# A change to a kernel

A Trainium2 kernel in raw Bass for eight cores. Each change is traced through the code before it is run; then its result is given, and at the end why.

## The inputs

From the reference program:

~~~python
D_MODEL = 1024
BATCH = 16
SEQ = 2048
DEPTH = 1
N_MOD = 9
D_FF = 2816
EPS = 1e-6
ATT_GROUPS = ((128, 1), (512, 4), (2048, 16))
ATT_HEADS_PER_GROUP = 4
ATT_HEADS = ATT_HEADS_PER_GROUP * len(ATT_GROUPS)
ATT_HEAD_DIM = 64
ATT_WIDTH = ATT_HEADS * ATT_HEAD_DIM
ATT_OUT_WIDTH = ATT_HEADS_PER_GROUP * ATT_HEAD_DIM
ALIBI_MAX = 8.0
GLA_HEADS = 4
GLA_KEY_DIM = D_MODEL // 2
GLA_VAL_DIM = D_MODEL
GLA_DK = GLA_KEY_DIM // GLA_HEADS
GLA_DV = GLA_VAL_DIM // GLA_HEADS
GLA_GATE_RANK = 16
GLA_TAU = 16.0
GLA_CHUNK = 64
IN_SPLITS = (ATT_WIDTH, ATT_WIDTH, ATT_WIDTH, GLA_KEY_DIM, GLA_KEY_DIM, GLA_VAL_DIM, GLA_VAL_DIM, GLA_GATE_RANK, D_MODEL, D_MODEL)
IN_WIDTH = sum(IN_SPLITS)
kernel_name = 'hybrid_dilated_attn_gla_macaron_adaln'
def setup_inputs(seed: int = 0) -> dict:
    key = jax.random.key(seed)
    ks = jax.random.split(key, 22)
    f32 = jnp.float32
    def nrm(k, shape, fan_in, scale=1.0):
        return jax.random.normal(k, shape, f32) * (scale * fan_in ** -0.5)
    def gain(k, shape):
        return 1.0 + 0.05 * jax.random.normal(k, shape, f32)
    return {
        'x': jax.random.normal(ks[0], (BATCH, SEQ, D_MODEL), f32),
        'c': jax.random.normal(ks[1], (BATCH, D_MODEL), f32),
        'w_mod': nrm(ks[2], (DEPTH, D_MODEL, N_MOD * D_MODEL), D_MODEL, 0.2),
        'b_mod': 0.01 * jax.random.normal(ks[3], (DEPTH, N_MOD * D_MODEL), f32),
        'g_ffn1': gain(ks[4], (DEPTH, D_MODEL)),
        'ffn1_w1': nrm(ks[5], (DEPTH, D_MODEL, D_FF), D_MODEL),
        'ffn1_w3': nrm(ks[6], (DEPTH, D_MODEL, D_FF), D_MODEL),
        'ffn1_w2': nrm(ks[7], (DEPTH, D_FF, D_MODEL), D_FF),
        'g_mix': gain(ks[8], (DEPTH, D_MODEL)),
        'w_in': nrm(ks[9], (DEPTH, D_MODEL, IN_WIDTH), D_MODEL),
        'q_norm_g': gain(ks[10], (DEPTH, ATT_HEAD_DIM)),
        'k_norm_g': gain(ks[11], (DEPTH, ATT_HEAD_DIM)),
        'gla_gate_up': nrm(ks[12], (DEPTH, GLA_GATE_RANK, GLA_KEY_DIM), GLA_GATE_RANK),
        'gla_gate_bias': 0.1 * jax.random.normal(ks[13], (DEPTH, GLA_KEY_DIM), f32),
        'gla_out_norm_g': gain(ks[14], (DEPTH, GLA_DV)),
        'w_branch_att': nrm(ks[15], (DEPTH, ATT_OUT_WIDTH, D_MODEL), ATT_OUT_WIDTH),
        'w_branch_gla': nrm(ks[16], (DEPTH, GLA_VAL_DIM, D_MODEL), GLA_VAL_DIM),
        'w_out': nrm(ks[17], (DEPTH, D_MODEL, D_MODEL), D_MODEL),
        'g_ffn2': gain(ks[18], (DEPTH, D_MODEL)),
        'ffn2_w1': nrm(ks[19], (DEPTH, D_MODEL, D_FF), D_MODEL),
        'ffn2_w3': nrm(ks[20], (DEPTH, D_MODEL, D_FF), D_MODEL),
        'ffn2_w2': nrm(ks[21], (DEPTH, D_FF, D_MODEL), D_FF),
    }
~~~

## The kernel

This version passes the check below. Parts that the changes do not touch are left out, as marked.

~~~python
import math
from contextlib import ExitStack
import numpy as np
import concourse.bass as bass
import concourse.mybir as mybir
from concourse.bass_utils import run_bass_kernel_spmd
F32 = mybir.dt.float32
BF16 = mybir.dt.bfloat16
AF = mybir.ActivationFunctionType
ALU = mybir.AluOpType
P = 128
S = 2048
D = 1024
DC = 8
NTS = 4
TS = 512
FF = 2816
NB = 2
EPS = 1e-6
DIL = (1, 4, 16)
OFF_AQ, OFF_AK, OFF_AV = 0, 768, 1536
OFF_GQ, OFF_GK, OFF_GV, OFF_GR, OFF_GD, OFF_GA, OFF_GG = 2304, 2816, 3328, 4352, 5376, 5392, 6416
IN_W = 7440
SLOPES = [2.0 ** (-8.0 * (i + 1) / 12.0) for i in range(12)]
C_ID, C_STEP, C_CAUS = 0, 128, 512
C_TOT = 640
ROUNDS = ((0, 8), (8, 8), (16, 6))
STAGES = tuple((ch, gi) for ch in range(2) for gi in (2, 1, 0))
NSTG = 2
NWB = 4
FINAL = [False]
class Signal:
    def __init__(self, sem, table):
        self.sem, self.table, self.n = sem, table, 0
    def add(self, *key):
        self.n += 1
        self.table[key] = self.n
        return self.sem
    def same(self, *key):
        self.table[key] = self.n
    def __call__(self, *key):
        return self.sem, self.table[key] if FINAL[0] else 1
class Landing:
    def __init__(self, sem, table):
        self.sem, self.table, self.n = sem, table, 0
    def add(self, *key):
        self.n += 16
        self.table[key] = self.n
        return self.sem
    def __call__(self, *key):
        return self.sem, self.table[key] if FINAL[0] else 16
class Waiter:
    def __init__(self, eng):
        self.eng, self.seen = eng, {}
    def wait_ge(self, sem, n):
        if n > 0 and self.seen.get(sem.name, 0) < n:
            self.seen[sem.name] = n
            self.eng.wait_ge(sem, n)
class Psum:
    def __init__(self, psum, psum16, rings, drained, where):
        self.f32, self.bf16, self.rings, self.drained = psum, psum16, rings, drained
        self.turn = {k: 0 for k in rings}
        self.holder = {}
        self.where = where
    def take(self, *key, ring=None):
        ring = self.rings[ring or key[0]]
        group = ring[1]
        bank = ring[0][self.turn.setdefault(group, 0) % len(ring[0])]
        self.turn[group] += 1
        old = self.holder.get(bank)
        self.holder[bank] = key
        self.where[key] = bank
        gone = self.drained[old[0]](*old[1:]) if old else (None, 0)
        return self.at(*key), gone
    def at(self, *key):
        b = self.where.get(key, 0)
        return self.f32[:, b * TS:(b + 1) * TS]
    def at16(self, *key):
        b = self.where.get(key, 0)
        return self.bf16[:, b * 2 * TS:(b + 1) * 2 * TS]
class Weights:
    def __init__(self, plan):
        self.plan = plan
        self.order, self.index, self.last = [], {}, {}
    def ask(self, key, kind):
        if key not in self.index:
            self.index[key] = len(self.order)
            self.order.append((key, kind))
        return self.plan["slot"][key] if FINAL[0] else 0
    def done(self, key, job, n):
        self.last[key] = (job, n)
    def settle(self, first):
        slot, before, cast_at, load_at = {}, {}, [], []
        holder, i, floor = {}, 0, 0
        for k, (key, kind) in enumerate(self.order):
            if kind == "wb":
                slot[key] = i % NWB
                place = ("wb", i % NWB)
                i += 1
            else:
                slot[key] = key[-1]
                place = ("w2", key[-1])
            old = holder.get(place)
            holder[place] = key
            before[key] = self.last[old][0] if old else ("mod", 4 + slot[key])
            if kind == "w2" and key[1] == 2 and key[3] == 0:
                before[key] = ("wo", key[2], 1, 1, 7)
            floor = max(floor, self.last[old][1] + 1 if old else first[0])
            cast_at.append(floor)
            load_at.append(max(cast_at[k - NSTG] if k >= NSTG else 0, first[min(k // 2, 2)]))
        self.plan.update(slot=slot, before=before, cast_at=cast_at, load_at=load_at, order=self.order)
def uses(dil, n, nn=1):
    if dil == 16:
        return list(range(NTS))
    if dil == 4:
        return list(range(n, n + nn))
    return sorted(set((n + i) // 4 for i in range(nn)))
def toks(dil, r, n, cnt=P):
    st0 = r + dil * P * n
    return slice(st0, st0 + dil * (cnt - 1) + 1, dil)
def steps_of(gi):
    dil = DIL[gi]
    nb = S // dil // P
    if nb == 1:
        return [[(r0 + a, 0, 1, a * P) for a in range(4)] for r0 in range(0, dil, 4)]
    return [[(r, n, 2, 0), (r, n + 1, 1 if n + 2 == nb else 2, 256)] for r in range(dil) for n in range(0, nb, 2)]
def timetable():
    T = []
    MM = 0.2156
    def at(t, *unit):
        T.append((t, len(T), unit))
    clock = [0.0]
    def pe(d, *unit):
        at(clock[0], *unit)
        clock[0] += d
    def norm_units(l, b, tt, t, uset_at=0):
        at(t + 0.8, "nsq", l, b, tt)
        at(t + 2.4, "nmul", l, b, tt)
        at(t + 6.5, "turn", l, b, tt)
        if tt % 4 == 3:
            at(uset_at + 7.2 if uset_at else t + 7.2, "uset", l, b, tt // 4)
# ... lines 142 to 146 left out
        def back(n=1):
            for _ in range(n):
                if bg:
                    u_ = bg.pop(0)
                    if u_[0] == "mod":
                        at(clock[0] + 0.3, "mset", u_[1])
                    pe(0.45 if u_[0] == "mod" else 0.1, *u_)
# ... lines 154 to 192 left out
    def attention(b):
        def dense(st):
            out = []
            for quarters in ((0, 1, 2), (3,)):
                for nm in "qk":
                    for ts in quarters:
                        out.append(("qk", b, st, nm, ts))
            for vq in range(4):
                out.append(("v", b, st, vq))
            return out
        t0 = clock[0]
        at(t0, "ones", b)
        for st in range(-1, 6):
            n = 0 if st < 0 else len(steps_of(STAGES[st][1]))
            dn = dense(st + 1) if st < 5 else [("gd", b, ts) for ts in range(NTS)] + gla_dense(b, 0)
            core = n * 2.9
            length = (22.9 if st < 5 else 9.0) + core
            length = max(length, n * 3.9)
            for i, un in enumerate(dn):
                t = t0 + (i + 0.3) * length / len(dn)
                at(t, *un)
                if un[0] == "qk":
                    at(t + 3.2, "sum", *un[1:])
            if b == 0 and 0 <= st < 4:
                for i in range(3):
                    t = t0 + (i + 0.5) * length / 3
                    at(t, "mod", 24 + 3 * st + i)
                    at(t + 0.05, "mset", 24 + 3 * st + i)
            if b == 0 and st == 4:
                at(t0 + 5, "modA", 2)
                at(t0 + 5, "modG", 2)
            if st == 5:
                gates(b, 0, t0 + 2.3 * length / len(dn))
            if n:
                for m in range(n):
                    t = t0 + (m + 0.2) * length / n
                    at(t, "sc", b, st, m)
                    at(t + 0.9, "ex", b, st, m)
                    at(t + 4.6, "pv", b, st, m)
            if st in (2, 5):
                for ts in range(NTS):
                    at(t0 + length + 4.2 + 0.1 * ts, "afin", b, st // 3, ts)
            t0 += length
        clock[0] = t0
    def gla_dense(b, s):
        return [("gq", b, s), ("gk", b, s), ("gv", b, s, 0), ("gv", b, s, 1)]
    def gates(b, s, t):
        at(t, "gt", b, s)
        at(t + 3.6, "gt2", b, s)
    def gla(b):
        t0 = clock[0]
        L = 10.2
        for s in range(16):
            if s < 15:
                dn = gla_dense(b, s + 1)
                gates(b, s + 1, t0 - (2.6 if s else 0.5))
                if s == 0:
                    dn = dn[2:] + dn[:2]
            else:
                dn = [("gr", b, 0, ts, dv) for ts in range(2) for dv in range(2)]
            for i, un in enumerate(dn):
                at(t0 + 1.5 + i * L / 5, *un)
            at(t0 + 0.1, "c1", b, s)
            at(t0 + 3.3, "c2", b, s, 0)
            at(t0 + 4.9, "c2", b, s, 1)
            at(t0 + 6.2, "c3", b, s, 0)
            at(t0 + 8.1, "c3", b, s, 1)
            at(t0 + 9.0, "c3n", b, s)
            at(t0 + 12.5, "c4", b, s)
            t0 += L
        rest = [("gr", b, hh, ts, dv) for hh in range(4) for ts in range(NTS) for dv in range(2)][4:]
        for un in rest:
            at(t0, *un)
            t0 += 1.75
        clock[0] = t0
    def merge(b):
        for th in range(2):
            for dp in range(4):
                for j in range(2):
                    for t2 in range(2):
                        pe(10 * MM, "ma", b, th, dp, j, t2)
                for j in range(2):
                    for t2 in range(2):
                        pe(16 * MM, "mb", b, th, dp, j, t2)
# ... lines 277 to 288 left out
        t0 = -36 + 3.8 * t if t < 8 else 32 + 4 * (t - 8)
# ... lines 290 to 302 left out
    T.sort(key=lambda x: (x[0], x[1]))
    return [x[2] for x in T]
def emit(nc, first):
    def din(name, shape):
        return nc.dram_tensor(name, list(shape), F32, kind="ExternalInput").ap()
# ... lines 308 to 325 left out
    y = nc.dram_tensor("y", [NB, S, D], F32, kind="ExternalOutput").ap()
    U = timetable()
# ... lines 328 to 332 left out
    def sb(name, shape, dt):
        return es.enter_context(nc.sbuf_tensor(name, list(shape), dt))
    with es:
        h = sb("h", [P, 16, D], F32)
        u = sb("u", [P, DC, S], BF16)
        KB = 512
        arena = sb("arena", [P, 56 * KB], BF16)
        stg = [sb(f"stg{i}", [P, 2048], F32) for i in range(NSTG)]
        wbs = [sb(f"wb{i}", [P, 2048], BF16) for i in range(NWB)]
        xs = [sb(f"xs{i}", [P, D], BF16) for i in range(4)]
        t32 = [sb(f"t32_{i}", [P, TS], F32) for i in range(4)]
        t16 = [sb(f"t16_{i}", [P, TS], BF16) for i in range(4)]
# ... lines 345 to 360 left out
        psum = es.enter_context(nc.psum_tensor("ps", [P, 8 * TS], F32))
# ... lines 362 to 366 left out
        ev = {n: Signal(es.enter_context(nc.semaphore(f"s_{n}")), tables.setdefault(n, {})) for n in names}
        landed = {n: Landing(es.enter_context(nc.semaphore(f"d_{n}")), tables.setdefault("d" + n, {}))
# ... lines 369 to 384 left out
        ALL = (0, 1, 2, 3, 4, 5, 6, 7)
        LO, HI = (0, 1, 2, 3), (4, 5, 6, 7)
# ... lines 387 to 393 left out
        ps = Psum(psum, psum16, rings, drained, first.setdefault("banks", {}))
        wt = Weights(first.setdefault("plan", {}))
# ... lines 396 to 400 left out
        oss = tiny[:, 16:24].rearrange("p (a c) -> p a c", a=2)
# ... lines 402 to 411 left out
        ident = t32[2][:, 0:P]
        def ar(k0, k1):
            return arena[:, k0 * KB:k1 * KB]
        gbuf = ar(0, 32).rearrange("p (f t) -> p f t", f=8)
        w2buf = ar(32, 48).rearrange("p (f d) -> p f d", f=8)
        acc = ar(0, 16).bitcast(F32).rearrange("p (j t) -> p j t", j=2)
        va = [ar(16 + 6 * i, 22 + 6 * i).rearrange("p (b f) -> p b f", b=16) for i in range(2)]
# ... lines 419 to 424 left out
        gv = [ar(36 + 2 * i, 38 + 2 * i).rearrange("p (c f) -> p c f", c=4) for i in range(2)]
        Sbf = ar(40, 43).rearrange("p (c f) -> p c f", c=6)
        T_ = [ar(43 + i, 44 + i).bitcast(F32) for i in range(2)]
        kt = ar(45, 46).rearrange("p (c f) -> p c f", c=4)
        on = ar(46, 48).rearrange("p (c f) -> p c f", c=4)
        am = [sc[:, i, :].rearrange("p (c f) -> p c f", c=4) for i in range(2)]
        merged = ar(32, 48).rearrange("p (c t) -> p c t", c=8)
        flat = [u[:, 2 * i:2 * i + 2, :].rearrange("p c t -> p (c t)").bitcast(F32) for i in range(4)]
        flat += [ar(8 * i, 8 * i + 8).bitcast(F32) for i in range(3)] + [None]
        flat += [ar(24 + 8 * i, 32 + 8 * i).bitcast(F32) for i in range(4)]
        pstage = [[z.rearrange("p (a b) -> p a b", a=DC)] if z is not None else
                  [g_[:].rearrange("p (a b) -> p a b", a=4) for g_ in gsh] for z in flat]
        pwb = [wbs[t % NWB][:].rearrange("p (a b) -> p a b", a=DC) for t in range(8)]
        pwb += [ar(16 + 4 * (t % 2), 20 + 4 * (t % 2)).rearrange("p (a b) -> p a b", a=DC) for t in range(8, 12)]
        def view(w, c0, ncol):
            return w.rearrange("(kc p) f -> p kc f", p=P)[:, :, c0:c0 + ncol]
        def gdt(ts):
            pb = 32 * (ts % 3)
            return gd[pb:pb + 16, (TS if ts == 3 else 0):(TS if ts == 3 else 0) + TS]
        def earlier(unit, n):
            i = ordinal[unit] - n
            return series[unit[0]][i][1:] if i >= 0 else None
        def sources(key):
            kind = key[0]
            if kind in ("w1", "w3"):
                l, f = key[1], key[3]
                return [(view(ffn_w[l][0 if kind == "w1" else 1], f * P, 256), DC, 256)]
            if kind == "w2":
                l, r, i = key[1], key[3], key[4]
                f0 = ROUNDS[r][0]
                return [(ffn_w[l][2].rearrange("(fc p) d -> p fc d", p=P)[:, f0 + 2 * i:f0 + 2 * i + 2, :], 2, D)]
            if kind == "wmod":
                return [(view(w_mod, key[1] * 256, 256), DC, 256)]
            if kind == "qk":
                ch, gi, off = key[2], key[3], OFF_AQ if key[4] == "q" else OFF_AK
                return [(view(w_in, off + gi * 256 + ch * P, P), DC, P)]
            if kind == "wv":
                return [(view(w_in, OFF_AV + key[3] * 256 + key[2] * P, P), DC, P)]
            if kind == "wgd":
                return [(view(w_in, OFF_GD, 16), DC, 16)]
            if kind == "wgqk":
                return [(view(w_in, OFF_GQ + key[2] * P, P), DC, P), (view(w_in, OFF_GK + key[2] * P, P), DC, P)]
            if kind == "wgv":
                return [(view(w_in, OFF_GV + key[2] * 256, 256), DC, 256)]
            if kind == "wgr":
                return [(view(w_in, OFF_GR + key[2] * 256, 256), DC, 256)]
            if kind == "wga":
                return [(view(w_in, OFF_GA + key[3] * 256, 256), DC, 256)]
            if kind == "wgg":
                return [(view(w_in, OFF_GG + key[3] * 256, 256), DC, 256)]
            if kind == "wba":
                return [(w_branch_att.rearrange("(kc p) d -> p kc d", p=P)[:, :, key[3] * 256:key[3] * 256 + 256], 2, 256)]
            if kind == "wbg":
                return [(view(w_branch_gla, key[3] * 256, 256), DC, 256)]
            if kind == "wo":
                dh, half = key[3], key[4]
                return [(w_out.rearrange("(kc p) d -> p kc d", p=P)[:, half * 4:half * 4 + 4, dh * 512:dh * 512 + 512], 4, 512)]
        def weight(key):
            j = wt.ask(key, "wb")
            o, parts = 0, []
            for (_, a, b_) in sources(key):
                parts.append(wbs[j][:, o:o + a * b_].rearrange("p (a b) -> p a b", a=a))
                o += a * b_
            return parts
        def row_buf(l, b):
            return gsh[(3 * b + l) % 2]
        @block.tensor
        def _(eng):
            q = Waiter(eng)
            def mm(out, lhsT, rhs, start, stop):
                return eng.matmul(out=out, lhsT=lhsT, rhs=rhs, start=start, stop=stop)
            def uready(l, b, ts):
                for i in range(4):
                    q.wait_ge(*(ev["uact"] if i % 2 == 0 else ev["udve"])(l, b, ts, i))
            def dense(job, wv, cols, ts, ring=None):
                out, gone = ps.take(*job, ring=ring)
                q.wait_ge(*gone)
                for kc in range(DC):
                    r = mm(out, wv[:, kc, cols], u[:, kc, ts * TS:(ts + 1) * TS], kc == 0, kc == DC - 1)
                r.then_inc(ev["ps"].add(*job), 1)
            def modmm(t, wv):
                out, gone = ps.take("mod", t, ring="mod" if t < 24 else "qk")
                q.wait_ge(*gone)
                for j in range(2):
                    for kc in range(DC):
                        r = mm(out[:, j * 2:j * 2 + 2], wv[:, kc, j * P:(j + 1) * P], cact[:, kc, :], kc == 0, kc == DC - 1)
                r.then_inc(ev["ps"].add("mod", t), 1)
            for n, un in enumerate(U):
                kind, k = un[0], un[1:]
# ... lines 514 to 523 left out
                elif kind == "mod":
                    t = k[0]
                    wv, = weight(("wmod", t))
                    q.wait_ge(*ev["cast"]("wmod", t))
                    modmm(t, wv)
                    wt.done(("wmod", t), ("mod", t), n)
# ... lines 530 to 590 left out
                elif kind == "sum":
# ... lines 592 to 594 left out
                    q.wait_ge(*ev["sq"](*k))
                    mm(out, bd_bf[:], sc[:, ordinal[un] % 2, :], True, True).then_inc(ev["ps"].add("sum", *k), 1)
                elif kind == "v":
                    b, st, vq = k
# ... lines 599 to 614 left out
                elif kind == "sc":
# ... lines 616 to 624 left out
                    for ts in range(NTS):
                        q.wait_ge(*ev["qkn"](b, st, "q", ts))
                        q.wait_ge(*ev["qkn"](b, st, "k", ts))
                    for idx, (r0, n0, nq, o) in enumerate(un_):
                        for hh in range(2):
                            prt = slice(hh * 64, hh * 64 + 64)
                            r = mm(outs[hh][:, o:o + nq * P], kb[st % 2][prt, toks(dil, r0, n0)],
                                   qb[st % 2][prt, toks(dil, r0, n0, nq * P)], True, True)
                            if idx == len(un_) - 1:
                                r.then_inc(ev["ps"].add("sc", b, st, m, hh), 1)
                elif kind == "pv":
                    b, st, m = k
                    ch, gi = STAGES[st]
                    dil = DIL[gi]
                    nb = S // dil // P
                    q.wait_ge(*ev["ones"](b))
                    un_ = steps_of(gi)[m]
                    for idx, (r0, n0, nq, o) in enumerate(un_):
                        tb = r0 * nb + n0
                        q.wait_ge(*(ev["vact"] if (tb // 4) % 2 == 0 else ev["vdve"])(b, st, tb // 4))
                        for hh in range(2):
                            q.wait_ge(*ev["ex"](b, st, m, hh))
                            e = t16[(m % 2) * 2 + hh]
                            for c_ in range(nq):
                                qb_ = tb + c_
                                job = ("pv", b, st, qb_ // 4, hh)
                                new = qb_ % 4 == 0 and (c_ == 1 or n0 == 0)
                                if new:
                                    _, gone = ps.take(*job)
                                    q.wait_ge(*gone)
                                out = ps.at(*job)
                                r = mm(out[:, (qb_ % 4) * P:(qb_ % 4) * P + P], va[st % 2][:, tb, hh * 64:hh * 64 + P],
                                       e[:, o + c_ * P:o + (c_ + 1) * P], new, tb % 4 == 3 and c_ == 0)
                                full = tb % 4 == 3 and c_ == 0
                                if full:
                                    r.then_inc(ev["ps"].add(*job), 1)
                    if full:
                        ev["ps"].same("pvm", b, st, m)
                    else:
                        r.then_inc(ev["ps"].add("pvm", b, st, m), 1)
                elif kind == "gd":
                    b, ts = k
                    wv, = weight(("wgd", b))
                    q.wait_ge(*ev["cast"]("wgd", b))
                    out, gone = ps.take("gd", b, ts)
                    q.wait_ge(*gone)
                    pb = 32 * (ts % 3)
                    for kc in range(DC):
                        r = mm(out[pb:pb + 16, :], wv[:, kc, :], u[:, kc, ts * TS:(ts + 1) * TS], kc == 0, kc == DC - 1)
                    r.then_inc(ev["ps"].add("gd", b, ts), 1)
                    wt.done(("wgd", b), ("gd", b, ts), n)
                elif kind == "gt":
                    b, s = k
                    hh, ts = s // 4, s % 4
# ... lines 679 to 681 left out
                    pb = 32 * (ts % 3)
                    mm(out, gup[pb:pb + 16, hh * P:(hh + 1) * P], gdt(ts), True, True).then_inc(ev["ps"].add("gt", *k), 1)
                elif kind in ("gq", "gk"):
                    b, s = k
# ... lines 686 to 734 left out
                elif kind == "c3":
# ... lines 736 to 741 left out
                    for j in range(2):
# ... lines 743 to 746 left out
                        if cc > 0:
                            q.wait_ge(*ev["S"](b, s if c4 else s - 1, (c4 - 1) % 4))
                            r = mm(o, qd[p][:, c4 * P:c4 * P + P], Sbf[:, (cc - 1) % 6, :], False, True)
                    r.then_inc(ev["ps"].add("c3", *k), 1)
                elif kind == "c4":
                    b, s = k
# ... lines 753 to 755 left out
                    for c4 in range(4):
                        q.wait_ge(*ev["on"](b, s, c4))
                    for dv in range(2):
                        for c4 in range(4):
# ... lines 760 to 821 left out
        def _(eng):
            q = Waiter(eng)
            def act(out, in_, func, bias=0.0, scale=1.0, accum_out=None):
                return eng.activation(out=out, in_=in_, func=func, bias=bias, scale=scale, accum_out=accum_out)
            def pro(out, in_):
                eng.dma_start(out=out, in_=in_).then_inc(landed["pro"].add("end"), 16)
            for un in U:
                kind, k = un[0], un[1:]
                if kind == "pro":
# ... lines 831 to 844 left out
                    q.wait_ge(*ev["smallT"]())
                    act(cact[:], cT.rearrange("p b n -> p n b"), AF.Silu).then_inc(ev["cact"].add(), 1)
                elif kind == "mod" and k[0] < 12 and k[0] % 2 == 1:
                    t = k[0]
                    if t >= 4:
                        q.wait_ge(*ev["ps"]("mod", t - (2 if t >= 10 else NWB)))
                    q.wait_ge(*landed[f"a{t}"]())
                    for i, src in enumerate(pstage[t]):
# ... lines 853 to 855 left out
                elif kind == "nsq":
# ... lines 857 to 867 left out
                    q.wait_ge(*ev["setup"]())
                    act(xs[kk][:], h[:, tt, :], AF.Square, accum_out=ssq[:, kk:kk + 1]).then_inc(ev["nsq"].add(*k), 1)
                    q.wait_ge(*ev["nsq"](*k))
                    act(rl[:, kk:kk + 1], ssq[:, kk:kk + 1], AF.Ln, kst[:, 0:1], 1.0 / D).then_inc(ev["nln"].add(*k), 1)
                    q.wait_ge(*ev["nln"](*k))
                    act(rr[:, kk:kk + 1], rl[:, kk:kk + 1], AF.Exp, scale=-0.5).then_inc(ev["nrr"].add(*k), 1)
                elif kind == "uset":
                    l, b, g = k
                    q.wait_ge(*ev["ps"]("turn", l, b, 4 * g + 3))
                    q.wait_ge(*ev["modA"](l))
                    for i in (0, 2):
                        for dc in (2 * i, 2 * i + 1):
# ... lines 880 to 882 left out
                elif kind == "ab":
# ... lines 884 to 886 left out
                    q.wait_ge(*ev["ps"]("a", *k))
                    act(t16[ordinal[un] % 4][:], ps.at("a", *k), AF.Silu).then_inc(ev["silu"].add(*k), 1)
                elif kind == "qk":
                    old = earlier(un, 2)
                    if old:
                        q.wait_ge(*ev["ps"]("sum", *old))
                    q.wait_ge(*ev["ps"]("qk", *k))
                    act(sc[:, ordinal[un] % 2, :], ps.at("qk", *k), AF.Square).then_inc(ev["sq"].add(*k), 1)
                elif kind == "sum":
                    r32 = t32[2 + ordinal[un] % 2]
# ... lines 897 to 899 left out
                    q.wait_ge(*ev["ps"]("sum", *k))
                    act(r32[:], ps.at("sum", *k), AF.Ln, kst[:, 0:1], 1.0 / 64).then_inc(ev["rln"].add(*k), 1)
                    q.wait_ge(*ev["rln"](*k))
                    act(r32[:], r32[:], AF.Exp, scale=-0.5).then_inc(ev["rstd"].add(*k), 1)
                elif kind == "v":
                    b, st, vq = k
# ... lines 906 to 909 left out
                elif kind == "ex":
# ... lines 911 to 914 left out
                    if old:
                        q.wait_ge(*ev["ps"]("pvm", *old))
                    for hh in range(2):
                        q.wait_ge(*ev["bias"](b, st, m, hh))
                        act(t16[(m % 2) * 2 + hh][:, 0:w_], t32[hh][:, 0:w_], AF.Exp).then_inc(ev["ex"].add(b, st, m, hh), 1)
                elif kind == "afin":
                    b, c_, ts = k
# ... lines 922 to 926 left out
                    for hh in range(2):
                        q.wait_ge(*ev["drain"](b, 3 * c_ + 2, 3, hh))
                    act(r_[0:64, :], acc[64:128, 0, sl], AF.Ln)
                    act(r_[64:128, :], acc[0:64, 1, sl], AF.Ln).then_inc(ev["aln"].add(*k), 1)
                    q.wait_ge(*ev["aln"](*k))
                    act(r_, r_, AF.Exp, scale=-1.0).then_inc(ev["aexp"].add(*k), 1)
                elif kind == "gd":
                    b, ts = k
# ... lines 935 to 937 left out
                elif kind == "gt":
# ... lines 939 to 945 left out
                    q.wait_ge(*ev["ps"]("gt", b, s))
                    act(et[:], ps.at("gt", b, s), AF.Exp, negb[:, s // 4:s // 4 + 1], -1.0).then_inc(ev["g1"].add(b, s), 1)
                    q.wait_ge(*ev["g1"](b, s))
                    act(et[:], et[:], AF.Ln, kst[:, 1:2]).then_inc(ev["g2"].add(b, s), 1)
                elif kind == "gt2":
                    b, s = k
                    et, bt = t32[2 - 2 * (s % 2)], t32[3 - 2 * (s % 2)]
                    q.wait_ge(*ev["scan"](b, s))
                    if s >= 2:
                        q.wait_ge(*ev["T"](b, s - 2, 0))
                    act(ebl[:, s % 3, :], bt[:, 127:512:128], AF.Exp, scale=-1.0 / 16).then_inc(ev["g4"].add(b, s), 1)
                    act(et[:], bt[:], AF.Exp, kst[:, 2:3], -1.0 / 16).then_inc(ev["g3"].add(b, s), 1)
                    q.wait_ge(*ev["g4"](b, s))
                    q.wait_ge(*ev["g3"](b, s))
                    act(bt[:], bt[:], AF.Exp, scale=1.0 / 16).then_inc(ev["g5"].add(b, s), 1)
                elif kind == "gv":
                    b, s, half = k
# ... lines 963 to 965 left out
                            ev["gva"].add(*k), 1)
                elif kind == "c1":
                    q.wait_ge(*ev["ps"]("c1t", *k))
                    eng.copy(out=kt, in_=ps.at16("c1t", *k)[:, 0:TS].rearrange("p (c f) -> p c f", c=4)).then_inc(ev["kt"].add(*k), 1)
                elif kind == "c2":
                    b, s, i = k
                    for c4 in (2 * i, 2 * i + 1):
                        cc = (s % 4) * 4 + c4
                        if cc < 15:
                            q.wait_ge(*ev["T"](b, s, "chunk", c4))
                            act(Sbf[:, cc % 6, :], T_[cc % 2], AF.Copy, scale=ebl[:, s % 3, c4:c4 + 1]).then_inc(
                                ev["S"].add(b, s, c4), 1)
                elif kind == "c3":
                    b, s, i = k
                    p = s % 2
                    if s:
                        q.wait_ge(*ev["ps"]("c4", b, s - 1))
                    q.wait_ge(*ev["ps"]("c3", *k))
                    for j in range(2):
                        c4 = 2 * i + j
                        r = act(on[:, c4, :], ps.at("c3", *k)[:, j * 256:j * 256 + 256], AF.Square, accum_out=oss[:, p, c4:c4 + 1])
                    r.then_inc(ev["s3"].add(*k), 1)
                elif kind == "c3n":
                    b, s = k
                    p = s % 2
                    q.wait_ge(*ev["s3"](b, s, 1))
                    act(orr[:, p, :], oss[:, p, :], AF.Ln, kst[:, 0:1], 1.0 / 256).then_inc(ev["on3l"].add(*k), 1)
                    q.wait_ge(*ev["on3l"](*k))
                    act(orr[:, p, :], orr[:, p, :], AF.Exp, scale=-0.5).then_inc(ev["on3"].add(*k), 1)
                elif kind == "c4":
                    b, s = k
                    if s % 2 == 0:
                        q.wait_ge(*ev["afin"](b, 1, 3, 1))
                        q.wait_ge(*ev["ps"]("c4", b, s))
                        eng.copy(out=ogla[:, (s // 4) * 2:(s // 4) * 2 + 2, (s % 4) * TS:(s % 4 + 1) * TS],
                                 in_=ps.at16("c4", b, s).rearrange("p (a t) -> p a t", a=2)).then_inc(ev["c4a"].add(b, s), 1)
                elif kind == "gr":
# ... lines 1003 to 1005 left out
                    q.wait_ge(*ev["ps"]("gr", *k))
                    act(t32[2 + ordinal[un] % 2][:], ps.at("gr", *k), AF.Silu).then_inc(ev["sg"].add(*k), 1)
                elif kind in ("ma", "mb"):
                    i = ordinal[un]
# ... lines 1010 to 1015 left out
                    job = "ga" if kind == "ma" else "gg"
                    q.wait_ge(*ev["ps"](job, *k))
                    act(t32[i % 2][:], ps.at(job, *k), AF.Tanh, scale=0.5).then_inc(ev["th"].add("a" if kind == "ma" else "b", *k), 1)
        @block.vector
        def _(eng):
            q = Waiter(eng)
            def tt_(out, in0, in1, op):
                return eng.tensor_tensor(out=out, in0=in0, in1=in1, op=op)
            def ts_(out, in0, s1, s2, op0, op1=None):
                if op1 is None:
                    return eng.tensor_scalar(out=out, in0=in0, scalar1=s1, scalar2=None, op0=op0)
                return eng.tensor_scalar(out=out, in0=in0, scalar1=s1, scalar2=s2, op0=op0, op1=op1)
            def stt(out, in0, s, in1, op0, op1):
                return eng.scalar_tensor_tensor(out=out, in0=in0, scalar=s, in1=in1, op0=op0, op1=op1)
            def modset(t):
                q.wait_ge(*ev["ps"]("mod", t))
                for b in range(NB):
                    r = tt_(modT[:, 2 * t:2 * t + 2, b], ps.at("mod", t)[:, b:4:2], bmodT[:, 2 * t:2 * t + 2], ALU.add)
                r.then_inc(ev["mod"].add(t), 1)
            def modA(l):
                q.wait_ge(*ev["mod"](12 * l + 7))
                for b in range(NB):
                    r = stt(Amod[:, l, :, b], modT[:, l * 24 + 8:l * 24 + 16, b], 1.0, gT[:, l, :], ALU.add, ALU.mult)
                r.then_inc(ev["modA"].add(l), 1)
            for un in U:
                kind, k = un[0], un[1:]
# ... lines 1042 to 1062 left out
                elif kind == "mod":
                    t = k[0]
                    if t < 12 and t % 2 == 0:
                        if t >= 4:
                            q.wait_ge(*ev["ps"]("mod", t - (2 if t >= 10 else NWB)))
                        q.wait_ge(*landed[f"a{t}"]())
                        eng.tensor_copy(out=pwb[t], in_=pstage[t][0]).then_inc(ev["pst0d"].add(t), 1)
# ... lines 1070 to 1073 left out
                elif kind == "modG":
                    l, = k
                    q.wait_ge(*ev["mod"](12 * l + 11))
                    for b in range(NB):
                        r = ts_(Gmod[:, l, :, b], modT[:, l * 24 + 16:l * 24 + 24, b], 1.0, 0.5, ALU.add, ALU.mult)
                    r.then_inc(ev["modG"].add(l), 1)
                elif kind == "rows":
                    l, b = k
                    q.wait_ge(*ev["modG"](l))
                    for half in range(2):
                        tt_(t32[half][:].rearrange("p (a j) -> p a j", a=4), ident_bf[:].unsqueeze(1).to_broadcast([P, 4, P]),
# ... lines 1085 to 1099 left out
                elif kind == "uset":
                    l, b, g = k
                    q.wait_ge(*ev["ps"]("turn", l, b, 4 * g + 3))
                    q.wait_ge(*ev["modA"](l))
                    for i in (1, 3):
                        for dc in (2 * i, 2 * i + 1):
# ... lines 1106 to 1108 left out
                elif kind == "ab":
# ... lines 1110 to 1112 left out
                    q.wait_ge(*ev["ps"]("b", *k))
                    tt_(gbuf[:, f - f0, ts * TS:(ts + 1) * TS], ps.at("b", *k), t16[ordinal[un] % 4][:], ALU.mult).then_inc(
                        ev["g"].add(*k), 1)
                elif kind == "o":
# ... lines 1117 to 1134 left out
                elif kind == "ex":
# ... lines 1136 to 1141 left out
                    for hh in range(2):
# ... lines 1143 to 1153 left out
                        q.wait_ge(*ev["ps"]("sc", b, st, m, hh))
                        stt(tv, sv, -SLOPES[gi * 4 + ch * 2 + hh] * DIL[gi], sp, ALU.mult, ALU.add).then_inc(
                            ev["bias"].add(b, st, m, hh), 1)
                elif kind == "pv":
# ... lines 1158 to 1162 left out
                    if tb % 4 == 3:
                        g = tb // 4
                        for hh in range(2):
# ... lines 1166 to 1170 left out
                            else:
                                av = acc[:, hh, :].rearrange("p (i c) -> p c i", c=16)[:, g * 4:g * 4 + 4, :]
                                pv_ = pv_.rearrange("p (a i) -> p a i", a=4)
                            q.wait_ge(*ev["ps"]("pv", b, st, g, hh))
                            if st == 3:
                                q.wait_ge(*ev["afin"](b, 0, 3, 1))
# ... lines 1177 to 1183 left out
                elif kind == "afin":
# ... lines 1185 to 1188 left out
                    for hh in range(2):
                        pr = slice(hh * 64, hh * 64 + 64)
                        tt_(oatt[pr, c_, sl], acc[pr, hh, sl], r_[pr, :], ALU.mult).then_inc(ev["afin"].add(*k, hh), 1)
                elif kind == "gt":
                    b, s = k
# ... lines 1194 to 1229 left out
                            s2, c2_ = (s, c4 - 2) if c4 >= 2 else (s - 1, c4 + 2)
                            q.wait_ge(*ev["S"](b, s2, c2_))
                        elif s:
                            q.wait_ge(*ev["S"](b, s - 1, 2))
                        if cc == 0:
                            r = eng.tensor_copy(out=T_[0], in_=pu)
                        else:
                            q.wait_ge(*ev["g4"](b, s0))
                            q.wait_ge(*ev["T"](b, s0, "chunk", c0))
                            r = stt(T_[cc % 2], T_[1 - cc % 2], ebl[:, s0 % 3, c0:c0 + 1], pu, ALU.mult, ALU.add)
                        r.then_inc(ev["T"].add(b, s, "chunk", c4), 1)
                    ev["T"].same(b, s, i)
                elif kind == "c3n":
                    b, s = k
                    q.wait_ge(*ev["on3"](*k))
                    for c4 in range(4):
                        ts_(on[:, c4, :], ps.at("c3", b, s, c4 // 2)[:, (c4 % 2) * 256:(c4 % 2) * 256 + 256],
                            orr[:, s % 2, c4:c4 + 1], None, ALU.mult).then_inc(ev["on"].add(b, s, c4), 1)
                elif kind == "c4":
                    b, s = k
                    if s % 2 == 1:
                        q.wait_ge(*ev["ps"]("c4", b, s))
                        eng.tensor_copy(out=ogla[:, (s // 4) * 2:(s // 4) * 2 + 2, (s % 4) * TS:(s % 4 + 1) * TS],
                                        in_=ps.at16("c4", b, s).rearrange("p (a t) -> p a t", a=2)).then_inc(ev["c4d"].add(b, s), 1)
                elif kind == "gr":
                    b, hh, ts, dv = k
                    s = 4 * hh + ts
                    og = ogla[:, hh * 2 + dv, ts * TS:(ts + 1) * TS]
                    q.wait_ge(*(ev["c4d"] if s % 2 else ev["c4a"])(b, s))
                    q.wait_ge(*ev["sg"](*k))
                    stt(og, t32[2 + ordinal[un] % 2][:], gno[:, dv:dv + 1], og, ALU.mult, ALU.mult).then_inc(ev["og"].add(*k), 1)
# ... lines 1261 to 1281 left out
        def _(eng):
# ... lines 1283 to 1285 left out
            for n, un in enumerate(U):
                while done < len(plan["order"]) and plan["cast_at"][done] <= n:
                    key, to = plan["order"][done]
                    size = sum(a * b_ for (_, a, b_) in sources(key))
                    st = stg[done % NSTG][:, 0:size]
                    q.wait_ge(*landed[f"stg{done % NSTG}"](key))
                    q.wait_ge(*ev["ps"](*plan["before"][key]))
                    if key[0] == "w2":
                        l, b, r_, i = key[1:]
                        q.wait_ge(*ev["rows"](l, b, 1))
                        r = eng.tensor_tensor(out=w2buf[:, 2 * i:2 * i + 2, :], in0=st.rearrange("p (a b) -> p a b", a=2),
                                              in1=row_buf(l, b)[:].unsqueeze(1).to_broadcast([P, 2, D]), op=ALU.mult)
                    elif key[0] == "wo":
                        b, th, dh, half = key[1:]
                        q.wait_ge(*ev["rows"](1, b, 1))
                        r = eng.tensor_tensor(
                            out=wbs[plan["slot"][key]][:].rearrange("p (a b) -> p a b", a=4), in0=st.rearrange("p (a b) -> p a b", a=4),
                            in1=row_buf(1, b)[:, dh * TS:(dh + 1) * TS].unsqueeze(1).to_broadcast([P, 4, TS]), op=ALU.mult)
                    else:
                        r = eng.tensor_copy(out=wbs[plan["slot"][key]][:, 0:size], in_=st)
                    r.then_inc(ev["cast"].add(*key), 1)
                    done += 1
                if un[0] == "ones":
                    b, = un[1:]
                    q.wait_ge(*ev["ps"]("o", 0, b, 2, 15, 1))
                    eng.memset(va[0][:, :, 64:128], 1.0)
                    eng.memset(va[1][:, :, 64:128], 1.0).then_inc(ev["ones"].add(b), 1)
        @block.sync
        def _(eng):
            q = Waiter(eng)
            plan = wt.plan
            done = 0
            for n, un in enumerate(U):
                while done < len(plan["order"]) and plan["load_at"][done] <= n:
                    key, _ = plan["order"][done]
                    if done >= NSTG:
                        q.wait_ge(*ev["cast"](*plan["order"][done - NSTG][0]))
                    o = 0
                    for (src, a, b_) in sources(key):
# ... lines 1325 to 1348 left out
def build_nc():
    first = {}
    for final in (False, True):
        FINAL[0] = final
        nc = bass.Bass("TRN2", target_bir_lowering=False, dynamic_dma_scratch_size=1024)
        emit(nc, first)
    return nc
def make_consts():
# ... lines 1357 to 1360 left out
    BIG = 1.0e4
# ... lines 1362 to 1368 left out
_NC_CACHE = {}
def _run(inputs, ncores=8):
    key = ncores
    if key not in _NC_CACHE:
# ... lines 1373 to 1397 left out
def kernel(**inputs):
    res = _run(inputs)
    return np.concatenate([np.asarray(r["y"], dtype=np.float32) for r in res.results], axis=0)
~~~

## The check

Each version is built for the chip and then run in the instruction-level simulator with its race detector on. The run must end, and the outputs must be finite and agree with the reference within bounds. A version can fail by a data race, a semaphore race, a deadlock, NaN or inf, wrong values, a read of memory that it has not written, or a refusal by the build. The simulator fills memory that was never written with NaN and refuses most reads of bytes that still belong to an earlier tile.

## Change 1, to the kernel above

~~~diff
--- before.py
+++ after.py
@@ -97,12 +97,17 @@
                 slot[key] = i % NWB
                 place = ("wb", i % NWB)
                 i += 1
+            elif kind == "wm":
+                slot[key] = key[1] % 2
+                place = ("wm", key[1] % 2)
             else:
                 slot[key] = key[-1]
                 place = ("w2", key[-1])
             old = holder.get(place)
             holder[place] = key
             before[key] = self.last[old][0] if old else ("mod", 4 + slot[key])
+            if kind == "wm" and not old:
+                before[key] = ("pvm", 0, 5, 7)
             if kind == "w2" and key[1] == 2 and key[3] == 0:
                 before[key] = ("wo", key[2], 1, 1, 7)
             floor = max(floor, self.last[old][1] + 1 if old else first[0])
@@ -213,14 +218,6 @@
                 at(t, *un)
                 if un[0] == "qk":
                     at(t + 3.2, "sum", *un[1:])
-            if b == 0 and 0 <= st < 4:
-                for i in range(3):
-                    t = t0 + (i + 0.5) * length / 3
-                    at(t, "mod", 24 + 3 * st + i)
-                    at(t + 0.05, "mset", 24 + 3 * st + i)
-            if b == 0 and st == 4:
-                at(t0 + 5, "modA", 2)
-                at(t0 + 5, "modG", 2)
             if st == 5:
                 gates(b, 0, t0 + 2.3 * length / len(dn))
             if n:
@@ -252,13 +249,19 @@
                 dn = [("gr", b, 0, ts, dv) for ts in range(2) for dv in range(2)]
             for i, un in enumerate(dn):
                 at(t0 + 1.5 + i * L / 5, *un)
+            if b == 0 and 1 <= s < 13:
+                at(t0 + 3.0, "mod", 23 + s)
+                at(t0 + 3.05, "mset", 23 + s)
+            if b == 0 and s == 13:
+                at(t0 + 3.0, "modA", 2)
+                at(t0 + 3.0, "modG", 2)
             at(t0 + 0.1, "c1", b, s)
             at(t0 + 3.3, "c2", b, s, 0)
             at(t0 + 4.9, "c2", b, s, 1)
             at(t0 + 6.2, "c3", b, s, 0)
             at(t0 + 8.1, "c3", b, s, 1)
             at(t0 + 9.0, "c3n", b, s)
-            at(t0 + 12.5, "c4", b, s)
+            at(t0 + 16.0, "c4", b, s)
             t0 += L
         rest = [("gr", b, hh, ts, dv) for hh in range(4) for ts in range(NTS) for dv in range(2)][4:]
         for un in rest:
@@ -438,6 +441,7 @@
         pwb += [ar(16 + 4 * (t % 2), 20 + 4 * (t % 2)).rearrange("p (a b) -> p a b", a=DC) for t in range(8, 12)]
         def view(w, c0, ncol):
             return w.rearrange("(kc p) f -> p kc f", p=P)[:, :, c0:c0 + ncol]
+        wm = [ar(24 + 4 * i, 28 + 4 * i) for i in range(2)]
         def gdt(ts):
             pb = 32 * (ts % 3)
             return gd[pb:pb + 16, (TS if ts == 3 else 0):(TS if ts == 3 else 0) + TS]
@@ -480,6 +484,9 @@
                 dh, half = key[3], key[4]
                 return [(w_out.rearrange("(kc p) d -> p kc d", p=P)[:, half * 4:half * 4 + 4, dh * 512:dh * 512 + 512], 4, 512)]
         def weight(key):
+            if key[0] == "wmod" and key[1] >= 24:
+                j = wt.ask(key, "wm")
+                return [wm[j].rearrange("p (a b) -> p a b", a=DC)]
             j = wt.ask(key, "wb")
             o, parts = 0, []
             for (_, a, b_) in sources(key):
@@ -638,29 +645,32 @@
                     dil = DIL[gi]
                     nb = S // dil // P
                     q.wait_ge(*ev["ones"](b))
-                    un_ = steps_of(gi)[m]
-                    for idx, (r0, n0, nq, o) in enumerate(un_):
+                    def values(tb, hh, e, qb_, new, full):
+                        job = ("pv", b, st, qb_ // 4, hh)
+                        if new:
+                            _, gone = ps.take(*job)
+                            q.wait_ge(*gone)
+                        r = mm(ps.at(*job)[:, (qb_ % 4) * P:(qb_ % 4) * P + P], va[st % 2][:, tb, hh * 64:hh * 64 + P], e, new, full)
+                        if full:
+                            r.then_inc(ev["ps"].add(*job), 1)
+                        return r
+                    cross = gi == 0 and m % 2 == 0 and m > 0
+                    if cross:
+                        for hh in range(2):
+                            r = values(2 * m - 1, hh, t16[2 + hh][:, 384:512], 2 * m, True, False)
+                        r.then_inc(ev["ps"].add("pvm", b, st, m - 1), 1)
+                    for (r0, n0, nq, o) in steps_of(gi)[m]:
                         tb = r0 * nb + n0
                         q.wait_ge(*(ev["vact"] if (tb // 4) % 2 == 0 else ev["vdve"])(b, st, tb // 4))
                         for hh in range(2):
                             q.wait_ge(*ev["ex"](b, st, m, hh))
                             e = t16[(m % 2) * 2 + hh]
-                            for c_ in range(nq):
-                                qb_ = tb + c_
-                                job = ("pv", b, st, qb_ // 4, hh)
-                                new = qb_ % 4 == 0 and (c_ == 1 or n0 == 0)
-                                if new:
-                                    _, gone = ps.take(*job)
-                                    q.wait_ge(*gone)
-                                out = ps.at(*job)
-                                r = mm(out[:, (qb_ % 4) * P:(qb_ % 4) * P + P], va[st % 2][:, tb, hh * 64:hh * 64 + P],
-                                       e[:, o + c_ * P:o + (c_ + 1) * P], new, tb % 4 == 3 and c_ == 0)
-                                full = tb % 4 == 3 and c_ == 0
-                                if full:
-                                    r.then_inc(ev["ps"].add(*job), 1)
-                    if full:
+                            r = values(tb, hh, e[:, o:o + P], tb, n0 == 0 and tb % 4 == 0, tb % 4 == 3)
+                            if nq == 2 and tb % 4 != 3:
+                                r = values(tb, hh, e[:, o + P:o + 2 * P], tb + 1, False, False)
+                    if tb % 4 == 3 and nq == 1:
                         ev["ps"].same("pvm", b, st, m)
-                    else:
+                    elif tb % 4 != 3:
                         r.then_inc(ev["ps"].add("pvm", b, st, m), 1)
                 elif kind == "gd":
                     b, ts = k
@@ -978,12 +988,10 @@
                 elif kind == "c3":
                     b, s, i = k
                     p = s % 2
-                    if s:
-                        q.wait_ge(*ev["ps"]("c4", b, s - 1))
                     q.wait_ge(*ev["ps"]("c3", *k))
                     for j in range(2):
                         c4 = 2 * i + j
-                        r = act(on[:, c4, :], ps.at("c3", *k)[:, j * 256:j * 256 + 256], AF.Square, accum_out=oss[:, p, c4:c4 + 1])
+                        r = act(t16[c4][:, 0:256], ps.at("c3", *k)[:, j * 256:j * 256 + 256], AF.Square, accum_out=oss[:, p, c4:c4 + 1])
                     r.then_inc(ev["s3"].add(*k), 1)
                 elif kind == "c3n":
                     b, s = k
@@ -1242,6 +1250,8 @@
                 elif kind == "c3n":
                     b, s = k
                     q.wait_ge(*ev["on3"](*k))
+                    if s:
+                        q.wait_ge(*ev["ps"]("c4", b, s - 1))
                     for c4 in range(4):
                         ts_(on[:, c4, :], ps.at("c3", b, s, c4 // 2)[:, (c4 % 2) * 256:(c4 % 2) * 256 + 256],
                             orr[:, s % 2, c4:c4 + 1], None, ALU.mult).then_inc(ev["on"].add(b, s, c4), 1)
@@ -1302,7 +1312,8 @@
                             out=wbs[plan["slot"][key]][:].rearrange("p (a b) -> p a b", a=4), in0=st.rearrange("p (a b) -> p a b", a=4),
                             in1=row_buf(1, b)[:, dh * TS:(dh + 1) * TS].unsqueeze(1).to_broadcast([P, 4, TS]), op=ALU.mult)
                     else:
-                        r = eng.tensor_copy(out=wbs[plan["slot"][key]][:, 0:size], in_=st)
+                        to = wm if key[0] == "wmod" and key[1] >= 24 else wbs
+                        r = eng.tensor_copy(out=to[plan["slot"][key]][:, 0:size], in_=st)
                     r.then_inc(ev["cast"].add(*key), 1)
                     done += 1
                 if un[0] == "ones":
~~~

### Trace

1. Hunks in order.
   - `settle` gains a kind "wm" with places `("wm", t % 2)`; a first user waits for `("pvm", 0, 5, 7)`.
   - Attention loses the `mod`/`mset` units 24..35 and `modA`/`modG` 2.
   - `gla` gains them at s = 1..12 and s = 13, and `c4` moves from +12.5 to +16.0.
   - `wm` is two views, `ar(24,28)` and `ar(28,32)`, each 2048 bf16.
   - `weight` returns them for t >= 24.
   - `pv` is rewritten, with a deferred `cross` product.
   - ACT `c3` writes `t16[c4][:, 0:256]` instead of `on`, and loses its wait on c4(s-1).
   - DVE `c3n` gains that wait.
   - The GpSimd cast picks `wm` or `wbs`.

2. Unit counts. `23 + s` for s = 1..12 gives t = 24..35, all twelve. `modA(2)` waits mod 31 and `modG(2)` waits mod 35; both sit at s = 13, after `mset` 35 at s = 12. Consumers of layer 2 wait on `ev["modA"]` or `ev["modG"]`. The printed `rows` writes `t32[half]`, which the gates occupy during GLA. Its exact place for layer 2 is left out.

3. Weight plan. Keys 24 and 25 have no `old`, so `before` is pvm(0,5,7); key 26 gets `("mod", 24)`, and so on to key 35, which gets `("mod", 33)`. Can the in-order GpSimd block on a wait that needs a later cast? The order list follows PE's asks. pvm(0,5,7) comes at 0.9*length + 4.6 in stage 5, about +1.4 into GLA, while mod 24 is asked at s = 1, about +13. Every key needed before pvm(0,5,7) therefore precedes key 24. `floor` never passes a key's own use, because the old user is an earlier unit. No cycle. The "wb" counter `i` skips wm keys, so `wbs` slots stay consistent with `before`.

4. Names and shapes: `to` is overwritten after unpacking and not needed again; `wm[j]` is a 2048-column AP, `size` is 8*256 = 2048, and the rearrange to 8 x 256 matches `modmm`. GpSimd writes SBUF only. No new space is used.

5. Who owns arena 24..32 before the cast? `va[1]` is `ar(22,28)`, read by `pv` in odd stages, stage 5 last. pvm(0,5,7) equals the count of the last full matmul, and the Trainium skill's tensor-engine page says that MATMULs complete in program order, so all reads of `va[1]` are done. Q and K buffers (definitions left out) are read by `sc` units earlier on the same queue. Could `r_` of `afin` lie there? Its definition is left out, and it runs at +4.2 of GLA; that stays a residual risk.

6. Who owns 24..32 after? `ogla` has 8 rows of 2048 bf16, 32 units, and ACT waits for `afin` before writing it, which suggests it starts over `acc` at unit 0. Then head 3 (rows 6, 7) is units 24..32, first written by c4 at s = 12. Does that hit a live weight? mod 35 is at t0(12)+3.0 and c4(12) at t0(12)+16.0; ACT waits `ev["ps"]("c4", b, s)`, a later PE increment than mod 35's. s = 13 on DVE waits likewise. The order is closed by that wait. A later `gbuf` write on DVE follows `mset` 35 there, which waited PE's last matmul.

7. `pv`, gi = 0 (nb = 16, 8 steps). m = 0: tb 0 is new; it writes blocks 0 and 1; tb 1 writes 1 and 2; pvm(0) is incremented. m = 1: tb 2 writes 2 and 3; tb 3 writes 3 as full and increments `pv`; nq = 2 with tb%4 == 3, so neither `same` nor `add` runs. m = 2: `cross` reads `t16[2+hh][:, 384:512]`, which is m = 1's second block at o = 256, and starts block 4; then pvm(1) is incremented. m = 4 and 6 do the same with tb 7 and 11. m = 7: tb 15, nq = 1, `same`. Every m gets its pvm key.

8. Accumulation there: the cross write for block 4 carries start, the tb 4 write to block 4 does not and adds; block 5 finds clear bits and overwrites. This matches the PSUM page's rule that the first matmul clears the whole bank's bits. For gi = 1, m odd ends at tb%4 == 3 with nq = 1, m even increments. For gi = 2, four tb per step with start at a = 0 only. All sums are the same set of products as before.

9. Does delaying pvm(1) create a deadlock? ACT `ex` for m = 3 waits pvm(1), incremented in pv(2) at t2+4.6. In stage 5 steps are about 4.02 apart, so that is t3+0.58, before ex(3) at t3+0.9; in stage 2 the gap is about 5.8, safer still. DVE drains group 0 in its pv(1) unit, before the cross take in pv(2). `t16[2+hh]` is overwritten by m = 3 only after pvm(1). Closed.

10. `t16` in `c3`. Is PE still reading exponentials there at s = 0? ACT waits `ps("c3", ...)` at +6.2, behind pv(5,7) at +1.4 on PE's queue. ACT rewriting `t16[c4]` at s+1 follows its own wait on `s3(b,s,1)` in `c3n`. The output is bf16 in SBUF, 256 columns in and out.

11. The removed ACT wait also protected `orr[:, p]`, which DVE reads two s earlier. Now: PE's c4(s-1) sits at t0(s)+5.8, before c3(s,0) at +6.2, and it waits `on(s-1)` from DVE. So ACT's wait on ps c3(s) implies DVE's reads through s-1 are done.
   `on` itself is now written by DVE alone, after `ps("c4", b, s-1)`; that unit precedes c3n(s) at +9.0. For s = 0, `on3` chains back through `s3` to PE. `Sbf` slot reuse (cc-6, read at the latest by c3(s-1,1)) is behind ACT's wait on that c3.

12. Shifted `c4` and PSUM rings: c4(s-1) now follows c2(s), which drains within its own unit; its order against c3 is unchanged. `mod` at +3.0 drains by `mset` at +3.05. The ring table is left out, but each printed drain is at its own unit or shortly after. `gr` for s = 15 comes near the end of `rest`, past c4(15) at +16.

13. Weighing: no fault follows from the printed lines. The riskiest access is the GpSimd write of `wm` over `va[1]` and the region `ogla` later takes; `before[key] = ("pvm", 0, 5, 7)` closes its start and the c4 wait on `ps` closes its end. If a fault exists, it would most likely be a race with an unprinted buffer in units 28..32. The forecast is a pass.

Verdict before the run: it passes the check (chance of passing: 75 in 100).

### Result

The version passed the check.

## Why change 1 passed

A near version deadlocked:

~~~text
DeadlockException: Deadlock detected!
simulate(): machine quiescent with 5 timeline(s) still parked — deadlock:
  Core 0: PE waits for PL, PL waits for PE.
  Core 0: PE is stuck at I-5950 (EventSemaphore, just before kernel.py:493): s_cast (Sem111) is 72 and must be >= 73. PL I-31725 (TensorCopy, kernel.py:1306) would add 1, but comes 1 instruction after I-31724, where PL is stuck; 225 more instructions would add to it.
  Core 0: PL is stuck at I-31724 (EventSemaphore, just before kernel.py:1306): s_ps (Sem100) is 679 and must be >= 695. PE I-5967 (Matmult, kernel.py:493) would add 1, but comes 17 instructions after I-5950, where PE is stuck; 1869 more instructions would add to it.
[cut]
~~~

From that version to this one:

~~~diff
--- before.py
+++ after.py
@@ -98,4 +98,7 @@
                 place = ("wb", i % NWB)
                 i += 1
+            elif kind == "wm":
+                slot[key] = key[1] % 2
+                place = ("wm", key[1] % 2)
             else:
                 slot[key] = key[-1]
@@ -104,4 +107,6 @@
             holder[place] = key
             before[key] = self.last[old][0] if old else ("mod", 4 + slot[key])
+            if kind == "wm" and not old:
+                before[key] = ("pvm", 0, 5, 7)
             if kind == "w2" and key[1] == 2 and key[3] == 0:
                 before[key] = ("wo", key[2], 1, 1, 7)
@@ -437,4 +442,5 @@
         def view(w, c0, ncol):
             return w.rearrange("(kc p) f -> p kc f", p=P)[:, :, c0:c0 + ncol]
+        wm = [ar(24 + 4 * i, 28 + 4 * i) for i in range(2)]
         def gdt(ts):
             pb = 32 * (ts % 3)
@@ -479,4 +485,7 @@
                 return [(w_out.rearrange("(kc p) d -> p kc d", p=P)[:, half * 4:half * 4 + 4, dh * 512:dh * 512 + 512], 4, 512)]
         def weight(key):
+            if key[0] == "wmod" and key[1] >= 24:
+                j = wt.ask(key, "wm")
+                return [wm[j].rearrange("p (a b) -> p a b", a=DC)]
             j = wt.ask(key, "wb")
             o, parts = 0, []
@@ -1304,5 +1313,6 @@
                             in1=row_buf(1, b)[:, dh * TS:(dh + 1) * TS].unsqueeze(1).to_broadcast([P, 4, TS]), op=ALU.mult)
                     else:
-                        r = eng.tensor_copy(out=wbs[plan["slot"][key]][:, 0:size], in_=st)
+                        to = wm if key[0] == "wmod" and key[1] >= 24 else wbs
+                        r = eng.tensor_copy(out=to[plan["slot"][key]][:, 0:size], in_=st)
                     r.then_inc(ev["cast"].add(*key), 1)
                     done += 1
~~~

The place most likely to break is the weight ring. In `sources`, `wgqk` and `wgv` are chosen by `key[2]`, a head, so one load likely serves four values of `s`. The `wbs` ring has `NWB` = 4 slots, given in order of first request. A `wmod` key every `s` would wrap the ring while a head's weights still have uses ahead.

`settle` makes each cast wait for the last job of the slot's old key, and PE waits for the cast. If that last job comes later on PE than the new weight, neither can move. The code decides this, and the near version shows it: Pool waits for `s_ps` 695 while PE stands at 679, and PE waits for `s_cast` 73 at 72. I-5967, 17 instructions after I-5950, fits one wait plus the 16 matmuls of `modmm`, so the stuck unit is likely a `mod`. By hand the first such key is 28, whose slot held `wgqk` of head 1 until `gk` at s = 7; the message does not name the key.

Here `place = ("wm", key[1] % 2)` keeps these weights out of the `wb` count. A `wm` slot's old holder is the `wmod` two before, always an earlier PE unit, and the first two wait for `("pvm", 0, 5, 7)`.

On a chip. No chip run of this version is shown, and a pass in the simulator leaves that open.

The trace in hindsight. The forecast was right. Step 3 decided it: old `wm` users are earlier units, and "wb" skips the new keys. It asked whether a cast can wait on later PE work, but never saw that head weights live for four `s`, so the reason for a separate ring went unstated; step 13 named the arena overlap as riskiest instead.

The recounts hold: 24..35 is twelve, pvm(0,5,7) falls 1.38 into GLA, and `c4` of s-1 at t0(s)+5.8.

Steps 2, 5, 6 and 12 leaned on left-out lines: the place of `rows`, `r_` and the Q and K buffers, the start of `ogla`, and the PSUM rings. The pass settles these for the simulator, including step 13's doubt about units 28..32.

To carry over. When loads are moved into a phase whose other weights stay live over several steps, walk the slot ring in request order and check that each slot's old holder has its last use before the new key's first use on PE.
